# A change to a kernel

A Trainium2 kernel in raw Bass. Each change is traced through the code before it is run; then its result is given, and at the end why.

## The inputs

From the reference program:

~~~python
D_MODEL = 1024
BATCH = 1
SEQ = 512
DEPTH = 2
DEC_BATCH = 8
DEC_SEQ = 8
PAST_LEN = 4096
PAGE_SIZE = 128
N_EVEN = (DEPTH + 1) // 2
N_ODD = DEPTH // 2
MIX_W = D_MODEL
GROUP_W = MIX_W // 2
H_A = 4
DK_A = GROUP_W // H_A
DV_A = GROUP_W // H_A
CONV_W = 4
CHUNK_A = 64
HD_B = 64
H_B = GROUP_W // HD_B
LR_W = 64
LR_A = 64
LR_G = 128
GN_EPS = 64e-5
H_C = 4
DV_C = GROUP_W // H_C
DK_C = DV_C // 2
LR_GK = 16
GLA_NORM = 16.0
CHUNK_C = 16
H_D = 4
DV_D = GROUP_W // H_D
DK_D = DV_D // 2
CHUNK_D = 64
D_FF = ((8 * D_MODEL // 3 + 255) // 256) * 256
N_MOD = 9
EPS = 1e-6
QK_A = H_A * DK_A
V_A = H_A * DV_A
A_WIDTHS = (QK_A, QK_A, V_A, H_A, H_A, V_A)
V_B = H_B * HD_B
B_WIDTHS = (V_B, V_B, V_B, LR_W, LR_A, LR_G)
QK_C = H_C * DK_C
V_C = H_C * DV_C
C_WIDTHS = (QK_C, QK_C, V_C, LR_GK, V_C)
QK_D = H_D * DK_D
V_D = H_D * DV_D
D_WIDTHS = (QK_D, QK_D, V_D, H_D, H_D, V_D)
P_A = sum(A_WIDTHS)
P_B = sum(B_WIDTHS)
P_C = sum(C_WIDTHS)
P_D = sum(D_WIDTHS)
P_EVEN = P_A + P_B
~~~

The reference program's inputs, by name, type and shape:

~~~text
x_prompt: float32 [1, 512, 1024]
x_sample: float32 [8, 8, 1024]
c_prompt: float32 [1, 1024]
c_sample: float32 [8, 1024]
state_xbuf_even: float32 [1, 8, 3, 1024]
state_delta: float32 [1, 8, 4, 128, 128]
state_rwkv: float32 [1, 8, 8, 64, 64]
state_gla: float32 [1, 8, 4, 64, 128]
state_mlstm_c: float32 [1, 8, 4, 64, 128]
state_mlstm_n: float32 [1, 8, 4, 64]
state_mlstm_m: float32 [1, 8, 4]
w_mod: float32 [2, 1024, 9216]
b_mod: float32 [2, 9216]
norm_gain: float32 [2, 3, 1024]
final_gain: float32 [1024]
w_ffn_gate: float32 [2, 2, 1024, 2816]
w_ffn_up: float32 [2, 2, 1024, 2816]
w_ffn_down: float32 [2, 2, 2816, 1024]
w_in_even: float32 [1, 1024, 3848]
w_out_even: float32 [1, 1024, 1024]
conv_w: float32 [1, 4, 1536]
a_log: float32 [1, 4]
dt_bias: float32 [1, 4]
gain_a: float32 [1, 128]
mu_b: float32 [1, 1792]
w0_b: float32 [1, 512]
w_w2: float32 [1, 64, 512]
a0_b: float32 [1, 512]
w_a2: float32 [1, 64, 512]
w_g2: float32 [1, 128, 512]
k_k: float32 [1, 512]
k_a: float32 [1, 512]
r_k: float32 [1, 8, 64]
lnx_gain: float32 [1, 512]
lnx_bias: float32 [1, 512]
w_in_odd: float32 [1, 1024, 3096]
w_out_odd: float32 [1, 1024, 1024]
w_gk2: float32 [1, 16, 256]
b_gk: float32 [1, 256]
gain_c: float32 [1, 128]
b_i: float32 [1, 4]
b_f: float32 [1, 4]
gain_d: float32 [1, 128]
~~~

## The kernel

This version passes the check below. Parts that the changes do not touch are left out, as marked.

~~~python
import concourse.bass as bass
from concourse import mybir
F32 = mybir.dt.float32
F32R = mybir.dt.float32r
ACT = mybir.ActivationFunctionType
ALU = mybir.AluOpType
P = 128
D = 1024
KT = D // P
TP = 512
NSEQ = 8
TS = 8
# ... lines 13 to 26 left out
CH = 128
NCH = TP // CH
# ... lines 29 to 64 left out
class Modulation:
# ... lines 66 to 68 left out
        self.done, self.cleared, self.copied, self.turned, self.biased, self.finished = (
            s.sem(f"mod{group}_{n}") for n in ("done", "cleared", "copied", "turned", "biased", "finished"))
# ... lines 71 to 82 left out
        kt, half, slot = step // 2, step % 2, step % slots
# ... lines 84 to 88 left out
    def copy(self, act):
        act.wait_ge(self.cleared, 1)
        act.wait_ge(self.done, MOD_STEPS)
        for j in range(4):
            at = slice(32 * j, 32 * j + NC)
            last = act.activation(self.by_vector[at].rearrange("p (a n) -> p a n", a=2),
                                  self.k.psum_pair(3)[at, :, 0:MOD_G], ACT.Copy)
        last.then_inc(self.copied, 1)
# ... lines 97 to 142 left out
class Stage:
    def __init__(self, kind, sublayer, edges, source=None):
        self.kind, self.sublayer, self.edges, self.source = kind, sublayer, edges, source
        self.units, self.of = [], {}
    @property
    def first(self):
# ... lines 149 to 159 left out
        at = n - TAIL_SKEW[kind]
        return [(m, both) for m in range(at)] + [(m, (a,)) for a in both for m in range(at, n)]
    at = HEAD_SKEW[kind] if skewed_head else 0
# ... lines 163 to 171 left out
class Norm:
    def __init__(self, k, s, number, stage, after, mod):
        self.k, self.stage, self.after, self.mod_of = k, stage, after, mod
# ... lines 175 to 221 left out
        for kt in range(KT):
# ... lines 223 to 226 left out
    def dve(self, dve, a):
# ... lines 228 to 236 left out
        if a == 1:
            rs = k.rows[:, None, TP:T].to_broadcast([P, KT, T - TP]).rearrange("p k (s t) -> p k s t", s=NSEQ)
# ... lines 239 to 258 left out
        for kt in range(KT + 1):
# ... lines 260 to 280 left out
        self.k, self.after, self.edges = k, after, after.edges
# ... lines 282 to 298 left out
        for kt in range(KT):
# ... lines 300 to 316 left out
def dense_chain(k, stages, begin=False, final=False):
# ... lines 318 to 338 left out
    at = LOW + 8 * T + 8 * 300
# ... lines 340 to 344 left out
    with nc.cleanup_on_exit():
# ... lines 346 to 398 left out
        with nc.Block() as block:
# ... lines 400 to 466 left out
            def _(pe):
# ... lines 468 to 475 left out
                for u in units:
# ... lines 477 to 487 left out
                    for piece in u.pieces:
# ... lines 489 to 492 left out
                        first = lo if u.kind == "down" else 0
# ... lines 494 to 555 left out
            def _(act):
# ... lines 557 to 619 left out
                if stages[0].source:
                    for kt in range(KT):
                        split_high(act, stages[0].source(kt), k.low_r[:, kt * T:(kt + 1) * T]).then_inc(source_high, 1)
# ... lines 623 to 647 left out
            def _(dve):
# ... lines 649 to 705 left out
                def mix(i):
# ... lines 707 to 712 left out
                    dve.tensor_tensor(d_s, prev_s, cur_s, ALU.subtract).then_inc(chain, 1)
# ... lines 714 to 783 left out
    def did(self, engine, name):
        self.said[engine] += 1
        assert self.count[engine][name] == self.said[engine], (engine, name)
        return self.sems[engine], 1
    def after(self, engine, name):
        return self.sems[engine], self.count[engine][name]
# ... lines 790 to 795 left out
        at = 64 + n * P
# ... lines 797 to 812 left out
        at = 32 - self.per_tile * (i + 1)
# ... lines 814 to 831 left out
ROW_GC, ROW_BETA, ROW_TO_END, COL_BETA_GC = 0, 1, 2, 3
def prepare_even(k):
# ... lines 834 to 842 left out
    rows = k.rows
# ... lines 844 to 855 left out
    with nc.cleanup_on_exit():
# ... lines 857 to 860 left out
        at = 22 * T
# ... lines 862 to 864 left out
        did, after = q.did, q.after
        loaded, kept, consts_loaded = s.sem("w2_loaded"), s.sem("x_kept"), s.sem("consts_loaded")
        with nc.Block() as block:
# ... lines 868 to 880 left out
            def _(act):
# ... lines 882 to 892 left out
                act.activation(softp, rows[0:4, :], ACT.Abs, bias=k.par("dt_bias")[0:4, :]).then_inc(*did("act", "abs"))
                act.wait_ge(*after("act", "abs"))
                act.activation(softp, softp, ACT.Exp, scale=-1.0).then_inc(*did("act", "exp"))
                act.wait_ge(*after("act", "exp"))
                act.activation(softp, softp, ACT.Ln, bias=1.0).then_inc(*did("act", "ln"))
                act.activation(ea[0:4, :], k.par("a_log")[0:4, :], ACT.Exp).then_inc(*did("act", "exp_a_log"))
                act.wait_ge(*after("dve", "rows_clear"))
                act.activation(rows[32:36, :], k.rows_b[0:4, :], ACT.Sigmoid).then_inc(*did("act", "beta"))
# ... lines 901 to 909 left out
                act.activation(rows[64:68, :], rows[64:68, :], ACT.Exp).then_inc(*did("act", "exp_to_end"))
# ... lines 911 to 918 left out
                act.activation(cols[0:64, 4, 3], cols[0:64, 4, 0], ACT.Exp).then_inc(*did("act", "exp_gc"))
# ... lines 920 to 924 left out
            def _(pe):
# ... lines 926 to 940 left out
                pe.transpose(k.psum[1][0:64, 0:P], rows[:, TP:T], k.mask("ident")).then_inc(*did("pe", "cols"))
# ... lines 942 to 956 left out
            def _(dve):
                dve.tensor_copy(k.rows_b[0:4, :], rows[32:36, :]).then_inc(*did("dve", "rows_b"))
                dve.wait_ge(*after("dve", "rows_b"))
                dve.memset(rows[32:64, :], 0.0)
                dve.memset(rows[64:128, :], 0.0).then_inc(*did("dve", "rows_clear"))
# ... lines 962 to 969 left out
                dve.tensor_tensor(softp, rows[0:4, :], softp, ALU.add).then_inc(*did("dve", "softplus"))
# ... lines 971 to 974 left out
                dve.tensor_tensor_scan(rows[0:4, :], k.resets[0:4, :], softp, 0.0, ALU.mult, ALU.add)\
                    .then_inc(*did("dve", "gc"))
                dve.wait_ge(*after("dve", "gc"))
# ... lines 978 to 1017 left out
def carve(region, at=0):
# ... lines 1019 to 1023 left out
    return take
EVEN_STREAMS = (0, 1, 2)
BLOCK = CH // 2
def even_prompt_orders():
    G = EVEN_STREAMS
# ... lines 1029 to 1054 stand in the diff
    return pe, act, dve, pool
def even_prompt_release(job):
    name, _, g = job.partition("_")
    g = f"_{g}" if g else ""
# ... lines 1059 to 1065 stand in the diff
def even_prompt(k):
    nc = k.nc
    n, G, chunks = CH, EVEN_STREAMS, range(NCH)
    pe_steps, act_steps, dve_steps, pool_steps = even_prompt_orders()
    H, Q = 4 * n, 4 * BLOCK
    take = carve(k.work[:, 0:WORK - 4 * T])
    new = lambda cols=H: take(cols)
    eR2, Em2, eref2 = [new(), new()], [new(4 * (n + 1)), new(4 * (n + 1))], [new(4), new(4)]
    En, Dm, DT, qg = new(), new(), new(), new()
    A = [Dm, new(Q), new(Q)]
    off = [new(Q) for _ in G]
    B, BT, C, CT, Pt, Ms16, Ms32 = ([new(Q) for _ in G] for _ in range(7))
    full = [new() for _ in G]
    Rq, Kq, KQD, KD, VBt, Vt, Bt, Kt = (new() for _ in range(8))
    KA, KR, RB = ([None, new(), new()] for _ in range(3))
    W, RW = new(), new()
    S, RS, S0s = new(512), new(256), new(256)
    v4 = lambda ap, part=slice(0, P): ap[part].rearrange("p (h n) -> p h n", h=4)
# ... lines 1084 to 1089 stand in the diff
        ph = Phase(nc)
        sched = Schedule(ph, pe=pe_steps, act=act_steps, dve=dve_steps, pool=pool_steps)
        number = {j: i for i, j in enumerate(pe_steps)}
        states_out, zeroed = ph.sem("states_out"), ph.sem("zeroed")
        bank = lambda job, c: k.psum[number[f"{job}@{c}"] % 8]
        after = lambda e, nm, c: sched.after(e, f"{nm}@{c}")
        def tokens(t, c, count=4):
            return k.big_buf[:, t * T:(t + count) * T].rearrange("p (h t) -> p h t", t=T)[:, :, c * CH:c * CH + n]
        def htokens(t, c):
            return k.h[:, t * T:(t + 4) * T].rearrange("p (h t) -> p h t", t=T)[:, :, c * CH:c * CH + n]
# ... lines 1100 to 1102 left out
        with nc.Block() as block:
# ... lines 1104 to 1111 left out
            def _(pool):
# ... lines 1113 to 1115 left out
                for g in G:
                    pool.memset(v4(full[g], bottom)[:, :, 0:BLOCK], 0.0).then_inc(zeroed, 1)
                pool.wait_ge(zeroed, 2 + len(G))
                for c in chunks:
                    def level(w, dst, g):
                        pool.wait_ge(*after("dve", "M1" if g == 0 else f"mm_{g}", c))
# ... lines 1122 to 1127 left out
                    pool.wait_ge(*after("act", "eR", c))
# ... lines 1129 to 1135 left out
            def _(pe):
                def claim(job, c):
                    i = number[f"{job}@{c}"]
                    if i >= 8:
                        earlier, _, of = pe_steps[i - 8].partition("@")
                        engine, step = even_prompt_release(earlier)
                        pe.wait_ge(*after(engine, step, of))
                    return bank(job, c)
                def done(job, c, ins):
                    ins.then_inc(*sched.did("pe", f"{job}@{c}"))
# ... lines 1146 to 1162 left out
                def diagonal_transposes(job, c, source):
                    b = claim(job, c)
                    for h in range(4):
                        for part in blocks:
                            last = pe.matmul(b[part, h * BLOCK:(h + 1) * BLOCK], source(h, part),
                                             k.mask("ident")[part, part], start=True, stop=True)
                    done(job, c, last)
                def ar(g, h, c, which):
                    return (htokens(NEG_KK, c)[:, h] if which == 0 else Rq[:, h * n:(h + 1) * n])[64 * (g - 1):64 * g]
                def bk(g, h, c, which):
                    return (htokens(KK_A, c)[:, h] if which == 0 else Kq[:, h * n:(h + 1) * n])[64 * (g - 1):64 * g]
                def rows_of_gc(c):
                    b = claim("R", c)
                    for h in range(4):
# ... lines 1177 to 1190 stand in the diff
                    for h in range(4):
                        pe.matmul(b[top, h * n:(h + 1) * n], kc[:, h, top], kc[:, h], start=True, stop=True)
                        pe.matmul(b[bottom, h * n:h * n + BLOCK], kc[:, h, bottom], kc[:, h, bottom],
                                  start=True, stop=True)
                        last = pe.matmul(b[bottom, h * n + BLOCK:(h + 1) * n], kc[:, h, bottom], kc[:, h, top],
                                         start=True, stop=True)
                    done("kk", c, last)
                def lower(c):
                    pe.wait_ge(*after("dve", "Bq", c))
                    b = {g: claim(f"m_{g}", c) for g in (1, 2)}
                    for h in range(4):
                        for rows, cols, place in ((top, top, 0), (bottom, bottom, 0), (bottom, top, BLOCK)):
                            last = {g: pe.matmul(b[g][rows, h * n + place:h * n + place + BLOCK], ar(g, h, c, 0)[:, rows],
                                                 bk(g, h, c, 0)[:, cols], start=True, stop=True) for g in (1, 2)}
# ... lines 1205 to 1210 stand in the diff
                            last = {g: pe.matmul(b[g][part, h * BLOCK:(h + 1) * BLOCK], bk(g, h, c, 0)[:, part],
# ... lines 1212 to 1219 stand in the diff
                        last = {g: pe.matmul(b[g][:, h * n:(h + 1) * n], left(g, h), right(g, h), start=True, stop=True)
                                for g in (1, 2)}
                    for g in (1, 2):
                        done(f"{name}_{g}", c, last[g])
                rows_of_gc(0)
# ... lines 1225 to 1227 left out
                for c in chunks:
                    follow = c + 1 < NCH
# ... lines 1230 to 1254 left out
                    for g in G:
# ... lines 1256 to 1258 left out
                        diagonal_transposes(f"tr16_{g}", c, lambda h, part: Pt[g][part, h * BLOCK:(h + 1) * BLOCK])
                    transposes("vt", c, lambda h: vc[:, h])
                    transposes("kt", c, lambda h: kc[:, h])
                    for g in G:
                        pe.wait_ge(*after("act", f"Y16_{g}", c))
                        pe.wait_ge(*after("dve", f"T16_{g}", c))
                        diagonal_blocks(f"z16_{g}", c, CT[g], C[g])
                    if c == 0:
                        pe.wait_ge(zeroed, 2 + len(G))
                    else:
# ... lines 1269 to 1322 stand in the diff
                    pe.wait_ge(*after("dve", "W2", c))
                    four("u", c, lambda h: full[0][:, h * n:(h + 1) * n], lambda h: W[:, h * P:(h + 1) * P], width=P)
                    pe.wait_ge(*after("act", "PZ64_2", c))
                    b = claim("ru", c)
                    for h in range(4):
                        for g in (1, 2):
                            hc = slice((2 * h + g - 1) * 64, (2 * h + g) * 64)
                            last = pe.matmul(b[:, hc], full[g][:, h * n:(h + 1) * n], RW[:, hc], start=True, stop=True)
                    done("ru", c, last)
                    if follow:
# ... lines 1333 to 1343 left out
                    pe.wait_ge(*after("act", "RKt", c))
# ... lines 1345 to 1365 left out
            def _(act):
                did = lambda nm, c: sched.did("act", f"{nm}@{c}")
                def copy(step, job, c, dst, part=slice(0, P), cols=Q):
                    act.wait_ge(*after("pe", job, c))
                    act.activation(dst[part, 0:cols], bank(job, c)[part, 0:cols], ACT.Copy).then_inc(*did(step, c))
                def exponents(c):
                    Em = Em2[c % 2]
                    e = Em.rearrange("p (t i) -> p t i", t=4)
                    act.wait_ge(*after("dve", "Eref", c))
                    act.activation(v4(En), e[:, :, 1:], ACT.Exp, scale=-1.0).then_inc(*did("E", c))
                    act.activation(eref2[c % 2].rearrange("p (t i) -> p t i", t=4), e[:, :, 0:1], ACT.Exp, scale=-1.0)\
# ... lines 1377 to 1386 stand in the diff
                    for g in (1, 2):
                        act.wait_ge(*after("dve", f"mm_{g}", c))
                        act.activation(v4(off[g], bottom), v4(bank(f"m_{g}", c), bottom)[:, :, BLOCK:], ACT.Copy)\
                            .then_inc(*did(f"off_{g}", c))
                def below_delta(c):
                    act.wait_ge(*after("dve", "M1", c))
                    act.activation(v4(off[0], bottom), v4(A[0], bottom)[:, :, BLOCK:], ACT.Copy).then_inc(*did("off_0", c))
# ... lines 1394 to 1396 left out
                for c in chunks:
                    follow = c + 1 < NCH
# ... lines 1399 to 1401 left out
                    for g in G:
                        copy(f"B2_{g}", f"sq2_{g}", c, B[g])
                        copy(f"BT2_{g}", f"sqt2_{g}", c, BT[g])
                    for g in G:
                        copy(f"C3_{g}", f"sq3_{g}", c, C[g])
                    copy("RVt", "rvt", c, Vt, cols=H)
                    for g in G:
                        copy(f"Y16_{g}", f"y16_{g}", c, C[g])
                    copy("RBt", "rbt", c, Bt, cols=H)
                    for g in G:
                        copy(f"Y32_{g}", f"y32_{g}", c, C[g])
                    for g in (1, 2):
# ... lines 1414 to 1424 stand in the diff
                            .then_inc(*did(f"PZ64_{g}", c))
                    if follow:
                        below(c + 1)
                    copy("U", "u", c, W, cols=H)
                    if follow:
                        below_delta(c + 1)
                    act.wait_ge(*after("pe", "o", c))
                    act.activation(tokens(Q_A, c), v4(bank("o", c)), ACT.Copy).then_inc(*did("O", c))
                    act.wait_ge(*after("pe", "ry", c))
                    act.activation(htokens(NEG_KK, c), v4(bank("ry", c)), ACT.Copy).then_inc(*did("RY", c))
            @block.vector
            def _(dve):
                did = lambda nm, c: sched.did("dve", f"{nm}@{c}")
                tt = dve.tensor_tensor
                E = lambda c: Em2[c % 2].rearrange("p (t i) -> p t i", t=4)
                def from_psum(step, job, c, dst, mask):
                    dve.wait_ge(*after("pe", job, c))
                    tt(v4(dst), v4(bank(job, c)[:, 0:dst.shape[-1]]), bc(mask), ALU.mult).then_inc(*did(step, c))
                def plus(step, job, c, g):
                    dve.wait_ge(*after("pe", job, c))
                    tt(Pt[g], Pt[g], bank(job, c)[:, 0:Q], ALU.add).then_inc(*did(step, c))
                def copy(step, job, c, dst, part=slice(0, P)):
                    dve.wait_ge(*after("pe", job, c))
                    dve.tensor_copy(dst[part], bank(job, c)[part, 0:dst.shape[-1]]).then_inc(*did(step, c))
                def decays(c):
                    lcc = k.lc.rearrange("p (t i) -> p t i", t=4)[:, :, c * CH:(c + 1) * CH]
                    mid = lcc[:, :, CH // 2 - 1:CH // 2]
                    tt(E(c)[:, :, 1:], lcc, mid.to_broadcast([P, 4, CH]), ALU.subtract).then_inc(*did("Et", c))
                    dve.tensor_scalar(E(c)[:, :, 0:1], mid, -1.0, None, ALU.mult).then_inc(*did("Eref", c))
                def differences(c):
                    gc = col(c, ROW_GC)(n)
                    dve.wait_ge(*after("pe", "R", c))
                    tt(v4(DT), v4(bank("R", c)), gc, ALU.subtract).then_inc(*did("d", c))
                    dve.wait_ge(*after("dve", "d", c))
                    tt(v4(DT), v4(DT), bc(k.big("not_above_eq")), ALU.subtract).then_inc(*did("dU", c))
# ... lines 1460 to 1467 stand in the diff
                    dve.wait_ge(*after("act", "exp_E", c))
                    tt(htokens(NEG_KK, c), htokens(NEG_KK, c), E(c)[:, :, 0:n], ALU.mult).then_inc(*did("Aq", c))
                    tt(htokens(KK_A, c), htokens(KK_A, c), v4(En), ALU.mult).then_inc(*did("Bq", c))
                def delta_lower(c):
                    dve.wait_ge(*after("pe", "kk", c))
                    dve.wait_ge(*after("act", "D", c))
                    dve.scalar_tensor_tensor(out=Dm, in0=bank("kk", c), scalar=-1.0, in1=Dm, op0=ALU.mult, op1=ALU.mult)\
                        .then_inc(*did("M0", c))
                    dve.wait_ge(*after("dve", "M0", c))
                    tt(v4(Dm), v4(Dm), col(c, ROW_BETA)(n), ALU.mult).then_inc(*did("M1", c))
                def rwkv_lower(c):
                    for g in (1, 2):
                        dve.wait_ge(*after("pe", f"m_{g}", c))
# ... lines 1481 to 1487 stand in the diff
                        dve.wait_ge(*after("dve", f"mtm_{g}", c))
                        tt(v4(Pt[g]), v4(BT[g]), bc(k.half("ident")), ALU.add).then_inc(*did(f"P0_{g}", c))
                decays(0)
                differences(0)
                weighted(0)
# ... lines 1493 to 1495 left out
                for c in chunks:
                    follow = c + 1 < NCH
                    if c:
                        dve.wait_ge(*after("pe", "ry", c - 1))
                    tt(v4(Rq), tokens(R_B, c), E(c)[:, :, 1:], ALU.mult).then_inc(*did("Rq", c))
                    tt(v4(Kq), tokens(K_B, c), v4(En), ALU.mult).then_inc(*did("Kq", c))
                    dve.wait_ge(*after("pe", "kq", c))
                    dve.wait_ge(*after("act", "DT", c))
                    tt(KQD, bank("kq", c), DT, ALU.mult).then_inc(*did("KQD", c))
# ... lines 1505 to 1518 left out
                    dve.wait_ge(*after("pe", "vt", c))
                    tt(v4(VBt), v4(bank("vt", c)), col(c, ROW_BETA)(P), ALU.mult).then_inc(*did("VB", c))
                    dve.wait_ge(*after("pe", "kt", c))
                    tt(v4(KD), v4(bank("kt", c)), col(c, ROW_TO_END)(P), ALU.mult).then_inc(*did("KD", c))
# ... lines 1523 to 1528 left out
                    tt(v4(S0s), v4(RS), eref2[c % 2].rearrange("p (t i) -> p t i", t=4).to_broadcast([P, 4, 64]), ALU.mult)\
                        .then_inc(*did("S0s", c))
                    dve.wait_ge(*after("pe", "ks", c))
                    tt(v4(W), v4(bank("ks", c)), col(c, COL_BETA_GC)(P), ALU.mult).then_inc(*did("W1", c))
                    dve.wait_ge(*after("dve", "W1", c))
                    tt(W, VBt, W, ALU.subtract).then_inc(*did("W2", c))
                    for g in G:
# ... lines 1536 to 1551 stand in the diff
                    copy("RU", "ru", c, RW)
                    if follow:
                        begin_inverse(c + 1)
                    dve.wait_ge(*after("pe", "s", c))
                    last = v4(eR2[c % 2])[:, :, n - 1:n].to_broadcast([P, 4, P])
                    tt(v4(S), v4(S), last, ALU.mult).then_inc(*did("S1", c))
                    dve.wait_ge(*after("dve", "S1", c))
                    tt(S, S, bank("s", c), ALU.add).then_inc(*did("S3", c))
                    dve.wait_ge(*after("pe", "rs", c))
                    tt(S0s, S0s, bank("rs", c)[:, 0:256], ALU.add).then_inc(*did("RS1", c))
                    dve.wait_ge(*after("dve", "RS1", c))
                    tt(v4(RS), v4(S0s), E(c)[:, :, n:n + 1].to_broadcast([P, 4, 64]), ALU.mult).then_inc(*did("RSn", c))
# ... lines 1564 to 1567 left out
    G = range(STREAMS)
# ... lines 1569 to 1588 left out
def even_jobs(sample):
    rw = [(f"{n}_{g}", ("dve", f"{n}m_{g}")) for g in (1, 2) for n in ("m", "mt", "rb", "ka", "kr")]
# ... lines 1591 to 1606 left out
def even_chunks(k, sample):
# ... lines 1608 to 1610 left out
    G = range(STREAMS)
# ... lines 1612 to 1644 left out
    H = 4 * n
    new = lambda cols=H: take(cols)
    eR, KQD = new(), new()
# ... lines 1648 to 1650 left out
    Vt, Bt, Kt = take(512), take(512), take(512)
# ... lines 1652 to 1656 left out
    RW, RU = take(512), take(512)
    KA, KR, RB = ([None, new(), new()] for _ in range(3))
    A, B, BT, C, CT, Pt = ([new() for _ in G] for _ in range(6))
    Dm, DT, En = C[0], CT[0], C[1]
    if sample:
        S = take(32 * P)
        RS = take(4 * NSEQ * 64)
# ... lines 1664 to 1667 left out
    else:
        S, RS, S0s = take(512), take(256), take(256)
        eref = take(4)
    mask = lambda nm, part=n: k.mask(nm)[0:part, 0:n]
    bc = lambda m: m[:, None, :].to_broadcast([n, 4, n])
    v4 = lambda ap, part=P: ap[0:part].rearrange("p (h n) -> p h n", h=4)
    sfx = "8" if sample else ""
    with nc.cleanup_on_exit():
# ... lines 1676 to 1679 left out
        def bank(job, c):
            return k.psum[job_number[names(job, c)] % 8]
# ... lines 1682 to 1688 left out
        with nc.Block() as block:
# ... lines 1690 to 1720 left out
            def _(pe):
                for c in chunks:
                    after = lambda e, nm: sched.after(e, names(nm, c))
                    def claim(job):
                        i = job_number[names(job, c)]
                        if i >= 8:
                            pe.wait_ge(*sched.after(*bank_freed_by[i - 8]))
                        return bank(job, c)
                    def done(job, ins):
                        ins.then_inc(*sched.did("pe", names(job, c)))
# ... lines 1731 to 1748 left out
                    def ar(g, h, which):
                        t, p = place(g, h)
                        return AR[p:p + 64, (2 * t + which) * n:(2 * t + which + 1) * n]
# ... lines 1752 to 1814 left out
                    def rwkv_u():
# ... lines 1816 to 1818 left out
                        for g in (1, 2):
                            for h in range(4):
                                hd = 2 * h + g - 1
# ... lines 1822 to 1826 left out
                    if not sample:
# ... lines 1828 to 1832 left out
                        pe.wait_ge(*after("dve", "S0s"))
                        pe.wait_ge(*after("act", "RVt"))
                        for g in (1, 2):
                            b = claim(f"rw_{g}")
                            for h in range(4):
                                out = b[:, h * 64:(h + 1) * 64]
                                t, p = place(g, h)
                                hd = 2 * h + g - 1
# ... lines 1841 to 1879 left out
                    else:
# ... lines 1881 to 1914 left out
                        pe.wait_ge(*after("dve", "RW"))
# ... lines 1916 to 1946 left out
            def _(act):
                for c in chunks:
# ... lines 1949 to 1951 left out
                    def copy(step, job, dst, part=n, cols=H):
                        act.wait_ge(*after("pe", job))
                        act.activation(dst[0:part, 0:cols], psum(job, part)[:, 0:cols], ACT.Copy).then_inc(*did(step))
                    act.wait_ge(*after("pe", "R"))
                    act.wait_ge(*after("dve", "d"))
                    act.activation(eR[:, 0:H], psum("R", P)[:, 0:H], ACT.Exp).then_inc(*did("eR"))
                    act.wait_ge(*after("dve", "dU"))
                    act.activation(DT[0:n], DT[0:n], ACT.Exp).then_inc(*did("DT"))
                    act.wait_ge(*after("dve", "dL"))
                    act.activation(Dm[0:n], Dm[0:n], ACT.Exp, scale=-1.0).then_inc(*did("D"))
                    act.wait_ge(*after("dve", "Eref"))
                    if sample:
                        e = Em.rearrange("p (b i) -> p b i", i=TS + 1)
                        act.activation(En.rearrange("p (b i) -> p b i", i=TS), e[:, :, 1:], ACT.Exp, scale=-1.0)\
                            .then_inc(*did("E"))
                    else:
                        e = Em.rearrange("p (t i) -> p t i", t=4)
                        act.activation(v4(En), e[:, :, 1:], ACT.Exp, scale=-1.0).then_inc(*did("E"))
                        act.activation(eref.rearrange("p (t i) -> p t i", t=4), e[:, :, 0:1], ACT.Exp, scale=-1.0)\
                            .then_inc(*did("exp_ref"))
                    act.wait_ge(*after("act", "E" if sample else "exp_ref"))
                    act.activation(Em, Em, ACT.Exp).then_inc(*did("exp_E"))
# ... lines 1974 to 1976 left out
                    for g in G:
                        if g == 0:
                            act.wait_ge(*after("dve", "KQD"))
                            act.wait_ge(*after("dve", "M0"))
# ... lines 1981 to 2009 left out
            def _(dve):
                for c in chunks:
# ... lines 2012 to 2019 left out
                    dve.tensor_tensor(v4(Dm, n), v4(psum("R")[:, 0:H], n), col(c, ROW_GC)(n), ALU.subtract)\
# ... lines 2021 to 2032 left out
                        dve.tensor_copy(E4[:, :, :, 1:], lcs).then_inc(*did("Eref"))
# ... lines 2034 to 2041 left out
                        dve.tensor_scalar(E4[:, :, 0:1], mid, -1.0, None, ALU.mult).then_inc(*did("Eref"))
# ... lines 2043 to 2047 left out
                    dve.tensor_tensor(v(ar4[:, :, 0]), v(htokens(NEG_KK, c)), E0, ALU.mult).then_inc(*did("Aq"))
                    dve.tensor_tensor(v(ar4[:, :, 1]), v(tokens(R_B, c)), E1, ALU.mult).then_inc(*did("Rq"))
                    dve.tensor_tensor(bk4[:, :, 0], htokens(KK_A, c), v4(En), ALU.mult).then_inc(*did("Bq"))
# ... lines 2051 to 2056 left out
                    dve.tensor_tensor(v4(A[0], n), v4(psum("kk")[:, 0:H], n), v4(Dm, n), ALU.mult).then_inc(*did("M0"))
                    dve.wait_ge(*after("dve", "M0"))
                    dve.tensor_tensor(v4(A[0], n), v4(A[0], n), col(c, ROW_BETA)(n), ALU.mult).then_inc(*did("M1"))
# ... lines 2060 to 2062 left out
                    dve.tensor_tensor(v4(KQD, n), v4(psum("kq")[:, 0:H], n), v4(DT, n), ALU.mult).then_inc(*did("KQD"))
# ... lines 2064 to 2069 left out
                        dve.tensor_tensor(v4(Pt[g], n), v4(BT[g], n), bc(mask("ident")), ALU.add).then_inc(*did(f"P0_{g}"))
# ... lines 2071 to 2080 left out
                    dve.tensor_tensor(v4(VBt, n), v4(psum("vt"), n), col(c, ROW_BETA)(P), ALU.mult).then_inc(*did("VB"))
                    dve.wait_ge(*after("pe", "kt"))
                    dve.tensor_tensor(v4(KDt, n), v4(psum("kt"), n), col(c, ROW_TO_END)(P), ALU.mult).then_inc(*did("KD"))
# ... lines 2084 to 2089 left out
                    def copy(step, job, dst, part=n, cols=H):
                        dve.wait_ge(*after("pe", job))
                        dve.tensor_copy(dst[0:part, 0:cols], psum(job, part)[:, 0:cols]).then_inc(*did(step))
# ... lines 2093 to 2116 left out
                        dve.tensor_tensor(v4(W), v4(psum("ks")), col(c, COL_BETA_GC)(P), ALU.mult).then_inc(*did("W1"))
# ... lines 2118 to 2126 left out
                        dve.tensor_tensor(S0s, S0s, psum("rs")[:, 0:256], ALU.add).then_inc(*did("RS1"))
# ... lines 2128 to 2130 left out
                    else:
# ... lines 2132 to 2138 left out
                        dve.tensor_tensor(RW[0:n], RW[0:n], psum("rw"), ALU.add).then_inc(*did("RW"))
# ... lines 2140 to 2145 left out
                        dve.tensor_tensor(htokens(NEG_KK, c), rko4[:, :, 1], v4(psum("ry", P)[:, 0:H]), ALU.add)\
# ... lines 2147 to 2170 left out
                        for t in range(4):
                            if t:
                                dve.wait_ge(*after("pe", f"rs{t - 1}"))
                            for nm, dst, src in (("RUm", RUw, RU), ("RVm", RVw, Vt)):
                                for half in range(2):
                                    hd = 2 * t + half
# ... lines 2177 to 2209 left out
        did, after = q.did, q.after
# ... lines 2211 to 2311 left out
Q_C, K_C, V_C, Z_C, Q_D, K_D, V_D, O_D, NARROW = 0, 2, 4, 8, 12, 14, 16, 20, 24
B16, B_C = 25, 27
SCALE_64 = 64.0 ** -0.5
def prepare_odd(k):
# ... lines 2316 to 2322 left out
    before = k.arena[0:4, 15 * T + 256:15 * T + 256 + NCH]
# ... lines 2324 to 2328 left out
    rfm, rw, rnm = (k.mrows[:, i * T:(i + 1) * T] for i in range(3))
# ... lines 2330 to 2337 left out
        did, after = q.did, q.after
# ... lines 2339 to 2480 left out
def odd_chunks(k, sample):
# ... lines 2482 to 2511 left out
    H, H2 = 4 * n, 2 * n
# ... lines 2513 to 2515 left out
    Q = {w: take(H2) for w in levels}
# ... lines 2517 to 2529 left out
    v4 = lambda ap, part=P: ap[0:part].rearrange("p (h n) -> p h n", h=4)
    par_of = lambda ap, g: ap[0:n].rearrange("p (t g i) -> p t g i", t=2, g=2)[:, :, g]
    bc = lambda m, cnt: m[:, None, :].to_broadcast([n, cnt, n])
    mask = lambda nm: k.mask(nm)[0:n, 0:n]
    sfx = "8" if sample else "16"
    with nc.cleanup_on_exit():
# ... lines 2536 to 2540 left out
        bank = lambda job, c: k.psum[number[names(job, c)] % 8]
# ... lines 2542 to 2546 left out
        with nc.Block() as block:
# ... lines 2548 to 2570 left out
            def _(pe):
                for c in chunks:
                    after = lambda e, nm: sched.after(e, names(nm, c))
                    def claim(job):
                        i = number[names(job, c)]
                        if i >= 8:
                            pe.wait_ge(*sched.after(*freed[i - 8]))
                        return bank(job, c)
                    def done(job, ins):
                        ins.then_inc(*sched.did("pe", names(job, c)))
                    def rows(job, source, matrices):
# ... lines 2582 to 2586 left out
                    rfm, rw, rnm = (k.mrows[:, i * T:(i + 1) * T] for i in range(3))
# ... lines 2588 to 2739 left out
            def _(dve):
                tt, ts, stt = dve.tensor_tensor, dve.tensor_scalar, dve.scalar_tensor_tensor
                for c in chunks:
# ... lines 2743 to 2758 left out
                    q, kk = tokens(Q_C, c, 2), tokens(K_C, c, 2)
# ... lines 2760 to 2880 left out
        did, after = q.did, q.after
# ... lines 2882 to 2915 left out
class Kernel:
# ... lines 2917 to 2919 left out
        def rounded(name, cols, at=0):
# ... lines 2921 to 2927 left out
        at = 3 * D + T
# ... lines 2929 to 2933 left out
        self.masks, self.bigs = self.consts[:, 0:N_MASK], self.consts[:, N_MASK:N_MASK + N_BIG]
        at = N_MASK + N_BIG
# ... lines 2936 to 2957 left out
        self.rows = sb("rows", T)
        self.cols = sb("cols", 5 * 16)
# ... lines 2960 to 2967 left out
    def mask(self, name):
        if name in BASE:
            at = BASE.index(name) * P
            return self.base[:, at:at + P]
        at = MASKS.index(name) * P
        return self.masks[:, at:at + P]
    def big(self, name):
        at = BIGS.index(name) * P
        return self.bigs[:, at:at + P]
    def half(self, name):
        at = HALVES.index(name) * P // 2
        return self.halves[:, at:at + P // 2]
    def par(self, name):
        at, width = PARAM[name]
        return self.params[:, at:at + width]
    def select(self, h):
        return self.selection[:, h * P:(h + 1) * P]
# ... lines 2985 to 3018 left out
        for at, lo, n in pieces:
# ... lines 3020 to 3128 left out
~~~

## The check

Each version is built for the chip and then run in the instruction-level simulator with its race detector on. The run must end, and the outputs must be finite and agree with the reference within bounds. A version can fail by a data race, a semaphore race, a deadlock, NaN or inf, wrong values, a read of memory that it has not written, or a refusal by the build. The simulator fills memory that was never written with NaN and refuses most reads of bytes that still belong to an earlier tile.

## Change 1, to the kernel above

~~~diff
--- before.py
+++ after.py
@@ -1029,26 +1029,27 @@
     each = lambda *names: [f"{n}_{g}" for g in G for n in names]
     two = lambda n: [f"{n}_1", f"{n}_2"]
     at = lambda c, names: [f"{n}@{c}" for n in names]
-    pe = at(0, ["R", "Rs", "kk"] + two("m") + two("mt") + ["mt_0"])
-    act = at(0, ["E", "exp_ref", "exp_E", "eR", "DT", "D", "off_1", "off_2", "off_0"])
-    masks = two("mm") + ["mtm_1", "B_1", "P0_1", "mtm_2", "B_2", "P0_2", "mtm_0", "B_0", "P0_0"]
-    dve = at(0, ["Et", "Eref", "d", "dU", "ds", "dL", "Aq", "Bq", "M0", "M1"] + masks)
+    pe = at(0, ["R", "kk"] + two("m") + ["mt_0"] + two("mt"))
+    act = at(0, ["E", "exp_ref", "exp_E", "DT", "eR", "D", "off_1", "off_2", "off_0"])
+    masks = two("mm") + each("mtm", "B", "P0")
+    dve = at(0, ["Et", "Eref", "d", "dU", "ds_top", "ds_bottom", "ds", "dL", "Aq", "Bq", "M0", "M1"] + masks)
     pool = []
     for c in range(NCH):
         follow = c + 1 < NCH
         ahead = lambda names: at(c + 1, names) if follow else []
         pe += at(c, each("sq1", "sqt1") + ["kq"] + each("x1", "sq2", "sqt2") + two("rb") + each("x2", "sq3") + two("ka")
-                 + each("x3") + ["rvt"] + two("kr") + each("y16", "tr16") + ["vt", "kt"] + each("z16") + ["ks", "rbt"]
-                 + each("y32", "tr32") + two("rw") + each("z32") + ["rkt"])
-        pe += ahead(["R", "Rs"]) + at(c, each("y64", "tr64")) + ahead(["kk"]) + at(c, each("z64"))
-        pe += ahead(two("m")) + at(c, ["u", "ru"]) + ahead(two("mt") + ["mt_0"]) + at(c, ["o", "s", "ry", "rs"])
+                 + each("x3") + ["rvt"] + two("kr") + each("y16", "tr16") + ["vt", "kt"] + each("z16") + ["ks", "rbt"])
+        pe += ahead(["R"]) + at(c, each("y32", "tr32") + two("rw") + each("z32") + ["rkt"])
+        pe += at(c, each("y64", "tr64")) + ahead(["kk"]) + at(c, ["z64_0", "z64_1", "z64_2"])
+        pe += ahead(two("m")) + at(c, ["u", "ru"]) + ahead(["mt_0"] + two("mt")) + at(c, ["o", "s", "ry", "rs"])
         act += at(c, each("C1", "CT1") + each("B2", "BT2") + each("C3") + ["RVt"] + each("Y16") + ["RBt"] + each("Y32")
-                  + two("RW") + ["RKt"]) + ahead(["E", "exp_ref", "exp_E", "eR", "DT", "D"])
+                  + two("RW")) + ahead(["E", "exp_ref", "exp_E", "DT", "eR", "D"]) + at(c, ["RKt"])
         act += at(c, each("Y64") + each("PZ64")) + ahead(["off_1", "off_2"]) + at(c, ["U"]) + ahead(["off_0"]) \
             + at(c, ["O", "RY"])
         dve += at(c, ["Rq", "Kq", "KQD"] + each("P1") + two("rbm") + each("P2") + two("kam") + each("P3") + two("krm")
                   + each("T16") + ["VB", "KD"] + each("PZ16") + ["S0s", "W1", "W2"] + each("T32"))
-        dve += ahead(["Et", "Eref"]) + at(c, each("PZ32t", "PZ32")) + ahead(["d", "dU", "ds", "dL", "Aq", "Bq"])
+        dve += ahead(["Et", "Eref", "d", "dU", "ds_top", "ds_bottom", "ds", "dL"]) + at(c, each("PZ32t", "PZ32"))
+        dve += ahead(["Aq", "Bq"])
         dve += at(c, each("T64")) + ahead(["M0", "M1"] + two("mm")) + at(c, ["RU"]) + ahead(masks[2:]) \
             + at(c, ["S1", "S3", "RS1", "RSn"])
         pool += at(c, each("Ms16") + ["QG"] + each("Ms32"))
@@ -1059,7 +1060,7 @@
     by_act = {"R": "eR", "m": "off", "rvt": "RVt", "rbt": "RBt", "rkt": "RKt", "sq1": "C1", "sqt1": "CT1", "sq2": "B2",
               "sqt2": "BT2", "sq3": "C3", "y16": "Y16", "y32": "Y32", "y64": "Y64", "z64": "PZ64", "rw": "RW", "u": "U",
               "o": "O", "ry": "RY"}
-    by_dve = {"Rs": "ds", "kk": "M0", "mt": "mtm", "kq": "KQD", "rb": "rbm", "ka": "kam", "kr": "krm", "vt": "VB",
+    by_dve = {"kk": "M0", "mt": "mtm", "kq": "KQD", "rb": "rbm", "ka": "kam", "kr": "krm", "vt": "VB",
               "kt": "KD", "x1": "P1", "x2": "P2", "x3": "P3", "tr16": "T16", "z16": "PZ16", "tr32": "T32", "z32": "PZ32",
               "tr64": "T64", "ks": "W1", "ru": "RU", "s": "S3", "rs": "RS1"}
     return ("act", by_act[name] + g) if name in by_act else ("dve", by_dve[name] + g)
@@ -1084,6 +1085,8 @@
     bc = lambda m: m[:, None, :].to_broadcast([P, 4, m.shape[-1]])
     top, bottom = slice(0, BLOCK), slice(BLOCK, P)
     blocks = (top, bottom)
+    def half_of(g):
+        return bottom if g == 1 else top
     def diagonal(g):
         return v4(A[0])[:, :, 0:BLOCK] if g == 0 else v4(A[g])
     with nc.cleanup_on_exit():
@@ -1177,14 +1180,6 @@
                         last = pe.matmul(b[:, h * n:(h + 1) * n], k.select(h)[0:4], k.rows[0:4, c * CH:(c + 1) * CH],
                                          start=True, stop=True)
                     done("R", c, last)
-                    b = claim("Rs", c)
-                    for h in range(4):
-                        pick = k.select(h)[0:4, 0:BLOCK]
-                        first, second = (k.rows[0:4, c * CH + i * BLOCK:c * CH + (i + 1) * BLOCK] for i in range(2))
-                        pe.matmul(b[top, h * n:(h + 1) * n], pick, k.rows[0:4, c * CH:(c + 1) * CH], start=True, stop=True)
-                        pe.matmul(b[bottom, h * n:h * n + BLOCK], pick, second, start=True, stop=True)
-                        last = pe.matmul(b[bottom, h * n + BLOCK:(h + 1) * n], pick, first, start=True, stop=True)
-                    done("Rs", c, last)
                 def keys(c):
                     kc = tokens(K_A, c)
                     b = claim("kk", c)
@@ -1205,6 +1200,8 @@
                     for g in (1, 2):
                         done(f"m_{g}", c, last[g])
                 def upper(c):
+                    pe.wait_ge(*after("dve", "M1", c))
+                    diagonal_transposes("mt_0", c, lambda h, part: A[0][part, h * n:h * n + BLOCK])
                     b = {g: claim(f"mt_{g}", c) for g in (1, 2)}
                     for h in range(4):
                         for part in blocks:
@@ -1212,8 +1209,6 @@
                                                  ar(g, h, c, 0)[:, part], start=True, stop=True) for g in (1, 2)}
                     for g in (1, 2):
                         done(f"mt_{g}", c, last[g])
-                    pe.wait_ge(*after("dve", "M1", c))
-                    diagonal_transposes("mt_0", c, lambda h, part: A[0][part, h * n:h * n + BLOCK])
                 def heads(name, c, left, right):
                     b = {g: claim(f"{name}_{g}", c) for g in (1, 2)}
                     for h in range(4):
@@ -1269,54 +1264,65 @@
                         pe.wait_ge(*after("dve", "S3", c - 1))
                     four("ks", c, lambda h: kc[:, h], lambda h: S[:, h * P:(h + 1) * P])
                     transposes("rbt", c, lambda h: htokens(KK_A, c)[:, h])
-                    for g in G:
+                    if follow:
+                        rows_of_gc(c + 1)
+                    def entering(heads_now, b):
+                        for h in heads_now:
+                            out = {g: b[g][:, h * 64:(h + 1) * 64] for g in (1, 2)}
+                            for g in (1, 2):
+                                pe.matmul(out[g], ar(g, h, c, 0), S0s[64 * (g - 1):64 * g, h * 64:(h + 1) * 64],
+                                          start=True, stop=False)
+                            for g in (1, 2):
+                                hd = 2 * h + g - 1
+                                last = pe.matmul(out[g], KA[g][:, h * n:(h + 1) * n], Vt[:, hd * 64:(hd + 1) * 64],
+                                                 start=False, stop=True)
+                                if h == 3:
+                                    done(f"rw_{g}", c, last)
+                    def level32(g):
                         pe.wait_ge(*after("pool", f"Ms32_{g}", c))
                         pe.wait_ge(*after("dve", f"PZ16_{g}", c))
                         diagonal_blocks(f"y32_{g}", c, Ms32[g], Pt[g])
                         diagonal_transposes(f"tr32_{g}", c, lambda h, part: Pt[g][part, h * BLOCK:(h + 1) * BLOCK])
+                    level32(0)
                     pe.wait_ge(*after("dve", "S0s", c))
                     pe.wait_ge(*after("dve", "kam_2", c))
                     pe.wait_ge(*after("act", "RVt", c))
                     b = {g: claim(f"rw_{g}", c) for g in (1, 2)}
-                    for h in range(4):
-                        out = {g: b[g][:, h * 64:(h + 1) * 64] for g in (1, 2)}
-                        for g in (1, 2):
-                            pe.matmul(out[g], ar(g, h, c, 0), S0s[64 * (g - 1):64 * g, h * 64:(h + 1) * 64],
-                                      start=True, stop=False)
-                        for g in (1, 2):
-                            hd = 2 * h + g - 1
-                            last = pe.matmul(out[g], KA[g][:, h * n:(h + 1) * n], Vt[:, hd * 64:(hd + 1) * 64],
-                                             start=False, stop=True)
-                            if h == 3:
-                                done(f"rw_{g}", c, last)
+                    entering((0,), b)
+                    level32(1)
+                    entering((1, 2), b)
+                    level32(2)
+                    entering((3,), b)
                     for g in G:
                         pe.wait_ge(*after("act", f"Y32_{g}", c))
                         pe.wait_ge(*after("dve", f"T32_{g}", c))
                         diagonal_blocks(f"z32_{g}", c, CT[g], C[g])
                     transposes("rkt", c, lambda h: Kq[:, h * n:(h + 1) * n])
-                    if follow:
-                        rows_of_gc(c + 1)
                     for g in G:
                         pe.wait_ge(*after("dve", f"PZ32_{g}", c))
                         pe.wait_ge(*after("act", f"off_{g}", c))
-                        b, bt = claim(f"y64_{g}", c), claim(f"tr64_{g}", c)
+                        b, bt, to = claim(f"y64_{g}", c), claim(f"tr64_{g}", c), half_of(g)
                         for h in range(4):
                             at = slice(h * BLOCK, (h + 1) * BLOCK)
-                            y = pe.matmul(b[top, at], off[g][bottom, at], full[g][bottom, h * n + BLOCK:(h + 1) * n],
+                            y = pe.matmul(b[to, at], off[g][bottom, at], full[g][bottom, h * n + BLOCK:(h + 1) * n],
                                           start=True, stop=True)
-                            tr = pe.transpose(bt[top, at], full[g][top, h * n:h * n + BLOCK], k.mask("ident")[top, top])
+                            tr = pe.matmul(bt[to, at], full[g][top, h * n:h * n + BLOCK], k.mask("ident")[top, top],
+                                           start=True, stop=True)
                         done(f"y64_{g}", c, y)
                         done(f"tr64_{g}", c, tr)
                     if follow:
                         keys(c + 1)
-                    for g in G:
-                        pe.wait_ge(*after("act", f"Y64_{g}", c))
-                        pe.wait_ge(*after("dve", f"T64_{g}", c))
-                        b = claim(f"z64_{g}", c)
+                    for streams in ((0, 1), (2,)):
+                        for g in streams:
+                            pe.wait_ge(*after("act", f"Y64_{g}", c))
+                            pe.wait_ge(*after("dve", f"T64_{g}", c))
+                        b = {g: claim(f"z64_{g}", c) for g in streams}
                         for h in range(4):
                             at = slice(h * BLOCK, (h + 1) * BLOCK)
-                            last = pe.matmul(b[top, at], CT[g][top, at], C[g][top, at], start=True, stop=True)
-                        done(f"z64_{g}", c, last)
+                            last = {g: pe.matmul(b[g][top, at], CT[g][half_of(g), at], C[g][half_of(g), at],
+                                                 start=True, stop=True) for g in streams}
+                        for g in streams:
+                            done(f"z64_{g}", c, last[g])
                     if follow:
                         lower(c + 1)
                     pe.wait_ge(*after("act", "PZ64_0", c))
@@ -1377,10 +1383,10 @@
                         .then_inc(*did("exp_ref", c))
                     act.wait_ge(*after("act", "exp_ref", c))
                     act.activation(Em, Em, ACT.Exp).then_inc(*did("exp_E", c))
-                    act.wait_ge(*after("dve", "d", c))
-                    act.activation(eR2[c % 2], bank("R", c), ACT.Exp).then_inc(*did("eR", c))
                     act.wait_ge(*after("dve", "dU", c))
                     act.activation(DT, DT, ACT.Exp).then_inc(*did("DT", c))
+                    act.wait_ge(*after("dve", "ds", c))
+                    act.activation(eR2[c % 2], bank("R", c), ACT.Exp).then_inc(*did("eR", c))
                     act.wait_ge(*after("dve", "dL", c))
                     act.activation(Dm, Dm, ACT.Exp, scale=-1.0).then_inc(*did("D", c))
                 def below(c):
@@ -1414,11 +1420,11 @@
                         act.wait_ge(*after("pe", f"rw_{g}", c))
                         act.activation(RW.rearrange("p (h g v) -> p h g v", h=4, g=2)[:, :, g - 1],
                                        v4(bank(f"rw_{g}", c)[:, 0:256]), ACT.Copy).then_inc(*did(f"RW_{g}", c))
-                    copy("RKt", "rkt", c, Kt, cols=H)
                     if follow:
                         exponents(c + 1)
-                    for g in G:
-                        copy(f"Y64_{g}", f"y64_{g}", c, C[g], part=top)
+                    copy("RKt", "rkt", c, Kt, cols=H)
+                    for g in G:
+                        copy(f"Y64_{g}", f"y64_{g}", c, C[g], part=half_of(g))
                     for g in G:
                         act.wait_ge(*after("pe", f"z64_{g}", c))
                         act.activation(v4(full[g], top)[:, :, BLOCK:], v4(bank(f"z64_{g}", c)[:, 0:Q], top), ACT.Copy)\
@@ -1460,8 +1466,11 @@
                     if c:
                         dve.wait_ge(*after("act", "off_0", c - 1))
                         dve.wait_ge(*after("pool", "Ms32_2", c - 1))
-                    dve.wait_ge(*after("pe", "Rs", c))
-                    tt(v4(Dm), v4(bank("Rs", c)), gc, ALU.subtract).then_inc(*did("ds", c))
+                    r = bank("R", c)
+                    tt(v4(Dm, top), v4(r, top), gc[top], ALU.subtract).then_inc(*did("ds_top", c))
+                    for at, source, step in ((0, BLOCK, "ds_bottom"), (BLOCK, 0, "ds")):
+                        tt(v4(Dm, bottom)[:, :, at:at + BLOCK], v4(r, bottom)[:, :, source:source + BLOCK],
+                           gc[bottom, :, 0:BLOCK], ALU.subtract).then_inc(*did(step, c))
                     dve.wait_ge(*after("dve", "ds", c))
                     tt(v4(Dm), v4(Dm), bc(k.big("not_below_turned")), ALU.add).then_inc(*did("dL", c))
                 def weighted(c):
@@ -1481,7 +1490,7 @@
                         tt(v4(A[g]), v4(bank(f"m_{g}", c))[:, :, 0:BLOCK], bc(k.half("below")), ALU.mult)\
                             .then_inc(*did(f"mm_{g}", c))
                 def begin_inverse(c):
-                    for g in (1, 2, 0):
+                    for g in G:
                         from_psum(f"mtm_{g}", f"mt_{g}", c, BT[g], k.half("above16"))
                         dve.wait_ge(*after("dve", f"mm_{g}" if g else "M1", c))
                         tt(v4(B[g]), diagonal(g), bc(k.half("below16")), ALU.mult).then_inc(*did(f"B_{g}", c))
@@ -1536,16 +1545,16 @@
                         copy(f"T32_{g}", f"tr32_{g}", c, CT[g])
                     if follow:
                         decays(c + 1)
+                        differences(c + 1)
                     for g in G:
                         dve.wait_ge(*after("pe", f"z32_{g}", c))
                         for part, at, step in ((top, 0, "PZ32t"), (bottom, BLOCK, "PZ32")):
                             tt(v4(full[g], part)[:, :, at:at + BLOCK], v4(Pt[g], part),
                                v4(bank(f"z32_{g}", c)[:, 0:Q], part), ALU.add).then_inc(*did(f"{step}_{g}", c))
                     if follow:
-                        differences(c + 1)
                         weighted(c + 1)
                     for g in G:
-                        copy(f"T64_{g}", f"tr64_{g}", c, CT[g], part=top)
+                        copy(f"T64_{g}", f"tr64_{g}", c, CT[g], part=half_of(g))
                     if follow:
                         delta_lower(c + 1)
                         rwkv_lower(c + 1)
~~~

### Trace

1. The hunks in order.
   - `even_prompt_orders`: drops `Rs`; moves `mt_0` ahead of `mt_1`/`mt_2`; splits `ds` into `ds_top`, `ds_bottom`, `ds`; moves `R@c+1` ahead of `y32`; moves `RKt` after the next chunk's exponent steps; moves the next `d`..`dL` ahead of `PZ32t`. All `number[...] % 8` banks shift.
   - `even_prompt_release`: drops `Rs`, so bank `R` is released by `eR` only.
   - `half_of(g)`: bottom for stream 1, top otherwise.
   - `rows_of_gc`: the `Rs` matmuls go.
   - `upper`: the `mt_0` transposes go first.
   - PE chunk body: `rows_of_gc(c + 1)` after `rbt`; `rw` interleaved with `level32`; `y64`/`tr64`/`z64` use `half_of`.
   - ACT: `DT` before `eR`; `eR` waits on `ds`; `exponents(c + 1)` before `RKt`; `Y64` uses `half_of`.
   - DVE: `Dm` built from bank `R` in three pieces; `begin_inverse` in order 0, 1, 2; `differences(c + 1)` before `PZ32`; `T64` uses `half_of`.

2. PE job numbers. `G = (0, 1, 2)`, and `each` yields three entries per name. Prologue: R 0, kk 1, m_1 2, m_2 3, mt_0 4, mt_1 5, mt_2 6.
   Chunk 0: sq1/sqt1 7-12, kq 13, x1/sq2/sqt2 14-22, rb 23-24, x2/sq3 25-30, ka 31-32, x3 33-35, rvt 36, kr 37-38, y16/tr16 39-44, vt 45, kt 46, z16 47-49, ks 50, rbt 51.
   Then `pe += ahead(["R"]) + at(c, each("y32", "tr32") + two("rw") + ...`: R@1 52, y32_0 53, tr32_0 54, y32_1 55, tr32_1 56, y32_2 57, tr32_2 58, rw_1 59, rw_2 60, z32 61-63, rkt 64, y64/tr64 65-70, kk@1 71, z64 72-74, m@1 75-76, u 77, ru 78, mt_0@1 79, mt_1@1 80, mt_2@1 81, o 82, s 83, ry 84, rs 85.

3. Does the emission order match that list? `rows_of_gc(c + 1)` signals R. `level32(0)`, `level32(1)` and `level32(2)` each signal y32 then tr32. `entering` signals only at `if h == 3`, which is in `entering((3,), b)` after `level32(2)`. The signals are therefore R@1, y32_0 .. tr32_2, rw_1, rw_2, as listed, and the assert in `did` has no mismatch here.

4. Prologue: does putting `mt_0` first block anything? `upper` waits on `M1@0`, which needs `kk@0` and `D@0`. `D@0` needs `dL`, which needs `R@0`. None of these needs an `mt` job. `masks` is mm_1, mm_2, then mtm_0, B_0, P0_0, and so on, and `for g in G` in `begin_inverse` emits that order. This closes.

5. Bank `R` readers. DVE reads it in `d`, then in `ds_top`, `ds_bottom` and `ds`. ACT reads it in `eR` after `act.wait_ge(*after("dve", "ds", c))`. The Trainium skill's PSUM page makes simultaneous reads of one bank and quadrant by two engines a collision, and this wait keeps the two apart. Because `eR` is last, releasing the bank on `eR` covers the DVE reads too.

6. Are the `Dm` values the same? `Rs` put the whole row in the top half, the second block at bottom columns 0..63, and the first block at 64..127. The new bottom pieces use `(0, BLOCK)` and `(BLOCK, 0)`, giving the same placement. `select(h)` broadcasts the row to all 128 partitions, so bank `R` holds it on the bottom too. For bottom rows `gc[bottom, :, 0:BLOCK]` is a per-partition column repeated along `n`. The values agree.

7. Claims in the moved part of chunk 0. `claim` reads `pe_steps[i - 8]` and waits on its release step.
   - R@1: 52 - 8 = 44, tr16_2, released by `T16_2`. DVE emits it early. Closed.
   - y32_0: 45, vt, `VB`. tr32_0: 46, kt, `KD`. Closed.
   - rw_1: 59 - 8 = 51, rbt, `RBt`, which ACT emits before `Y32`. Closed.
   - rw_2: 60 - 8 = 52, R@1. `by_act` has `"R": "eR"`, so PE waits on `("act", "eR@1")`.

8. Can ACT reach `eR@1` while PE stands at that claim? The ACT list is `... each("Y32") + two("RW")) + ahead(["E", "exp_ref", "exp_E", "DT", "eR", "D"])`. The code agrees: the loop `for g in (1, 2): act.wait_ge(*after("pe", f"rw_{g}", c))` precedes `exponents(c + 1)`, and `eR` is emitted after those exponent steps. ACT therefore needs rw_1@0 and rw_2@0 before `eR@1`.

9. When does PE signal rw_1@0? The line `b = {g: claim(f"rw_{g}", c) for g in (1, 2)}` performs both claims before `entering((0,), b)`. Both signals come much later, in `entering((3,), b)`. At the claim, PE has signalled only up to tr32_0.
   ACT stops even sooner. `Y32_1` copies `y32_1@0`, which `level32(1)` emits after the claims. So ACT passes `Y32_0` and waits on y32_1@0, while PE waits on `eR@1`, several ACT steps further on.

10. Could another engine break the wait? The increment for `eR@1` sits on ACT's own `activation(eR2[c % 2], bank("R", c), ACT.Exp)`. `after` returns `self.count[engine][name]`, the position of that step in ACT's list. ACT executes in program order, so that count cannot be reached before Y32_1, Y32_2, RW_1 and RW_2 have signalled. DVE cannot supply it.

11. Is the distance of 8 an accident of chunk 0? From R@c+1 there are six y32/tr32 jobs, then rw_1, then rw_2: 6 + 2 = 8 for every chunk with `follow`. In chunk 3 `ahead` is empty, so the wait is absent there, but chunk 0 already stops. In the old order R stood after rkt, behind the `rw` claims, so this pairing did not exist. The cycle comes from the move.

12. Remaining places, briefly.
   - rw banks 59 % 8 = 3 and 60 % 8 = 4, against y32_1 7, tr32_1 0, y32_2 1 and tr32_2 2: the interleaving shares no bank with the open accumulations.
   - `half_of`: for stream 1, y64 and tr64 write bottom, `Y64`/`T64` copy bottom to bottom of `C[1]`/`CT[1]`, and z64_1 contracts bottom with bottom into top. Streams 0 and 1 use separate banks in the paired z64. The values are consistent.
   - `differences(c + 1)` ahead of PZ32 waits on `off_0@c` and `Ms32_2@c`. ACT signals the first before chunk c's copies, or in the prologue. `Ms32_2@c` is a pool step, and PE's y32_2 needs it as well. Part of the pool code is left out.
   - `RKt` after `D@c+1`: that `D` needs DVE `dL@c+1`, which now precedes PZ32. No wait on RKt is visible on that path.

13. Weighing. The rest traces as sound, but the cycle in steps 7 to 9 is certain on any schedule. In chunk 0 PE waits at the rw_2 claim for `eR@1`, and ACT needs y32_1, y32_2, rw_1 and rw_2 from PE first. No earlier fault appeared in the prologue or the first part of chunk 0. The forecast is a deadlock.

Verdict before the run: it deadlocks (chance of passing: 3 in 100).

### Result

The version deadlocked.

~~~text
DeadlockException: Deadlock detected!
simulate(): machine quiescent with 39 timeline(s) still parked — deadlock:
  core 0 I-10514: parked on SemWait { wait: SyncWait { sync_type: semaphore, id: 100, ant_name: Some("pe_steps_7508"), wait_mode: sem_ge_imm, wait_value: Some(56), wait_reg: None }, receive_overhead_ns: 8 }
  core 0 I-10905: parked on SemWait { wait: SyncWait { sync_type: semaphore, id: 100, ant_name: Some("pe_steps_7508"), wait_mode: sem_ge_imm, wait_value: Some(57), wait_reg: None }, receive_overhead_ns: 7 }
[cut]
~~~

## Trying a fix

Steps 7 to 9 already found this fault. The printed waits on `pe_steps_7508` for 56 and 57 fit `y32_1@0` (number 55) and `tr32_1@0` (56), wanted by `Y32_1` and `T32_1`. PE's own wait at the `rw_2` claim is likely in the cut part.

~~~diff
--- before.py
+++ after.py
@@ -1040,5 +1040,6 @@
         pe += at(c, each("sq1", "sqt1") + ["kq"] + each("x1", "sq2", "sqt2") + two("rb") + each("x2", "sq3") + two("ka")
                  + each("x3") + ["rvt"] + two("kr") + each("y16", "tr16") + ["vt", "kt"] + each("z16") + ["ks", "rbt"])
-        pe += ahead(["R"]) + at(c, each("y32", "tr32") + two("rw") + each("z32") + ["rkt"])
+        pe += at(c, ["y32_0", "tr32_0"]) + ahead(["R"])
+        pe += at(c, ["y32_1", "tr32_1", "y32_2", "tr32_2"] + two("rw") + each("z32") + ["rkt"])
         pe += at(c, each("y64", "tr64")) + ahead(["kk"]) + at(c, ["z64_0", "z64_1", "z64_2"])
         pe += ahead(two("m")) + at(c, ["u", "ru"]) + ahead(["mt_0"] + two("mt")) + at(c, ["o", "s", "ry", "rs"])
@@ -1265,6 +1266,4 @@
                     four("ks", c, lambda h: kc[:, h], lambda h: S[:, h * P:(h + 1) * P])
                     transposes("rbt", c, lambda h: htokens(KK_A, c)[:, h])
-                    if follow:
-                        rows_of_gc(c + 1)
                     def entering(heads_now, b):
                         for h in heads_now:
@@ -1285,4 +1284,6 @@
                         diagonal_transposes(f"tr32_{g}", c, lambda h, part: Pt[g][part, h * BLOCK:(h + 1) * BLOCK])
                     level32(0)
+                    if follow:
+                        rows_of_gc(c + 1)
                     pe.wait_ge(*after("dve", "S0s", c))
                     pe.wait_ge(*after("dve", "kam_2", c))
~~~

`R@1` becomes 54, so `rw_2` at 60 follows `y32_0` at 52 and waits on `Y32_0`, whose input is already signalled. The wait on `eR@1` moves to `z32_1` at 62, after both `rw` signals; `eR@1` needs DVE only through `ds@1`, which stands before `PZ32t_0`. In chunk 0 the numbers from 55 on keep their banks, and list and emission still agree. The risk is a race in the other moves or in left-out lines that the deadlock hid. Chance of passing: 87 in 100.

The patched version passed the check.

The run confirms that the cycle is gone and that nothing else in change 1 trips the check; the patched version was not run on a chip. The patch cures the fault. It gives up only the place of `R@c+1` ahead of `y32_0` and `tr32_0`, and makes the `z32_1` claim wait for `eR@c+1`, which ACT can reach by then. The `z32_1` claim is taken to stand in `diagonal_blocks`, whose lines are left out.

## Why change 1 failed

The rule comes from the code: a claim may wait only on a release that its engine can reach without results which the claiming engine still owes. Here waits in program order on PE and ACT formed a cycle. Before the change R followed the `rw` claims, so none of them waited for its release. A chip would hang likewise (not run), since such semaphore waits are unsatisfiable, a cause the Trainium skill's hang page names.

The trace in hindsight. Steps 7 to 9 decided it, and they hold. Step 1 goes too far in saying that all banks shift: `R@0`, `mt_1@0`, `mt_2@0` and the jobs from `y32_0@0` to `rkt@0` keep their numbers (0, 5, 6 and 53 to 64), and so their banks. The verdict did not use that sentence. Step 12 touched left-out pool code and said so; it did not carry the verdict. The patched version keeps the split `Dm` reads, `half_of`, the earlier `differences` and the later `RKt`, so the simulator met no fault in them there. For the chip that settles nothing.

To carry over. When a job is moved in a list that assigns banks by position modulo 8, recompute which job each claim from the first changed position on waits on, and check that the releasing step does not sit behind results that the claiming engine has yet to signal.
